# A change to a kernel

A Trainium2 kernel in raw Bass. Each change is traced through the code before it is run; then its result is given, and at the end why.

## The inputs

From the reference program:

~~~python
D_MODEL = 2048
BATCH = 1
SEQ = 512
DEPTH = 1
GMLP_CHUNK = 128
GMLP_GROUPS = 4
GMLP_GROUP_DIM = 128
GMLP_WIDTH = GMLP_GROUPS * GMLP_GROUP_DIM
DN_HEADS = 8
DN_HEAD_DIM = 128
DN_WIDTH = DN_HEADS * DN_HEAD_DIM
DN_CONV = 4
DN_CHUNK = 64
XA_HEADS = 4
XA_HEAD_DIM = 128
XA_WIDTH = XA_HEADS * XA_HEAD_DIM
N_MEM = 256
MIX_WIDTH = GMLP_WIDTH + DN_WIDTH + XA_WIDTH
EPS = 1e-6
SEG_WIDTHS = (GMLP_WIDTH, GMLP_WIDTH, GMLP_WIDTH,
              DN_WIDTH, DN_WIDTH, DN_WIDTH, DN_WIDTH, DN_HEADS, DN_HEADS,
              XA_WIDTH, XA_WIDTH)
IN_WIDTH = sum(SEG_WIDTHS)
SPLIT_POINTS = tuple(sum(SEG_WIDTHS[:i + 1]) for i in range(len(SEG_WIDTHS) - 1))
CHUNK = 64
Q_BLOCK = 128
HEAD_DIM = 128
D_MIX = D_MODEL
D_SB = D_MIX // 2
D_CH = D_MIX - D_SB
N_HEADS_SB = D_SB // HEAD_DIM
N_HEADS_CH = D_CH // HEAD_DIM
LEFT_CHUNKS = 8
BAND = LEFT_CHUNKS + 1
REL_CLIP = 256
N_REL = REL_CLIP + CHUNK
D_IN = 4 * D_SB + 4 * D_CH
NORM_EPS = 1e-6
NEG_BIG = -1e30
def setup_inputs(seed=0):
    out = dict(first_inputs(seed))
    for name, value in second_inputs(seed + 1).items():
        if name != "x":
            out[name + "_2"] = value
    return out
def setup_inputs(seed=0):
    import zlib
    import numpy as np
    out = dict(_drawn_inputs(seed))
    spreads = {}
    factors = {'gmlp_ln_g': 4.169,
     'gmlp_ln_b': 3.996,
     'gmlp_bs': 3.055,
     'mem_norm_g': 8.0,
     'norm_g_2': 6.546,
     'q_norm_g_2': 8.0,
     'k_norm_g_2': 8.0,
     'rel_bias_2': 8.0}
    for name, (base, spread) in spreads.items():
        noise = np.random.default_rng([zlib.crc32(name.encode()), seed]).standard_normal(out[name].shape)
        drawn = base * np.exp(spread * noise) if base else spread * noise
        out[name] = __import__('jax').numpy.asarray(drawn.astype(out[name].dtype))
    for name, factor in factors.items():
        out[name] = (out[name] * factor).astype(out[name].dtype)
    return out
~~~

## The kernel

This version passes the check below. Parts that the changes do not touch are left out, as marked.

~~~python
from contextlib import ExitStack
import numpy as np
import concourse.bass as bass
from concourse import mybir
P = 128
S = 512
D = 2048
KT = D // P
NB = S // P
EPS = 1e-6
SCALE = float(P) ** -0.5
NEG = -1e30
GM, DN, XA, MEM = 4, 8, 4, 256
SILU_FLOOR = -40.0
GELU_CUBE = 0.044715
GELU_SLOPE = 2.0 * (2.0 / 3.141592653589793) ** 0.5
U_MEM = 0
U_AB = U_MEM + 2 * XA
U_V = U_AB + 1
U_X = U_V + GM
U_DN = U_X + 2 * XA
U_ZU = U_DN + 4 * DN
U_O1 = U_ZU + 2 * GM
# ... lines 24 to 29 stand in the diff
C_LN, C_MEM, C_FIN, C_LN2 = 0, KT, 2 * KT, 3 * KT
C_GG, C_GB = 4 * KT, 4 * KT + GM
C_CONV = C_GB + GM
# ... lines 33 to 35 left out
C_ALL = C_DT + DN
# ... lines 37 to 41 left out
class Steps:
    def __init__(self, eng, sem):
        self.eng, self.sem, self.base, self.n = eng, sem, 0, 0
    def then(self, ins):
        self.n += 1
        ins.then_inc(self.sem, 1)
        self.eng.wait_ge(self.sem, self.base + self.n)
    def enter(self, i, per):
        self.start, self.per = self.n + self.base, per
        self.base, self.n = self.start + i * per, 0
    def leave(self, times):
        assert self.n == self.per, (self.n, self.per)
        self.base, self.n = self.start + times * self.per, 0
def build(nc, w, xT, memT, consts, params, ws_t, bs_b, rel, x1_dram, outT):
    with ExitStack() as ctx:
# ... lines 57 to 60 left out
        big = sb("big", [P, KT * S])
# ... lines 62 to 64 left out
        scratch = sb("scratch", [P, 33 * S])
        cst = sb("cst", [P, len(CONSTS) * P])
        par = sb("par", [P, C_ALL])
# ... lines 68 to 72 left out
        pb = [ctx.enter_context(nc.psum_tensor(f"pb{i}", [P, S], F32)) for i in range(6)]
        def tl(i, n=1):
            return scratch[:, i * S:(i + n) * S]
        C = {n: cst[:, i * P:(i + 1) * P] for i, n in enumerate(CONSTS)}
        m_hi, m_lo = act_lo[:, 0:KT * MEM], act_lo[:, KT * MEM:2 * KT * MEM]
        Y, E, SS, SQ = tl(0), tl(1), tl(2), tl(3)
        GV, VTOK = tl(4, 4), tl(12, 4)
        MK, MV = tl(16, 2), tl(18, 2)
        GZ = tl(20)
        CQ, CZ, PM, PT = tl(20), tl(21), tl(22, 2), tl(24, 2)
        MVI = tl(26)[:, 0:2 * P]
        GSQ, GR, GMEAN = tl(24, 4), tl(28), tl(29)
        QT, KTT, VT, SZ = tl(20), tl(21), tl(22), tl(23)
        GSEL, BSEL, EG, DEC, KB, AT, AI, KBG, KDEC = (tl(i) for i in range(24, 33))
# ... lines 87 to 93 stand in the diff
        MEMRAW, MR, XR = tl(4, 8), tl(12), tl(13)
        wsT, bsb = tl(30), tl(31)
        def blk(a, c, n=1):
            return a[:, c * P:(c + n) * P]
        def v3(a):
            return a.rearrange("p (c t) -> p c t", t=P)
        UP = [0, 512, 896, 1152]
        UN = [S - P * b for b in range(NB)]
        DO = [0, 128, 384, 768]
        DNN = [P * (b + 1) for b in range(NB)]
        names = """consts_in cst_in par_in mem_in x_in w_in0 w_in1 hi lo unit evac act_hi act_lo
            mem_sq mem_acc mem_ss mem_r x_sq x_acc x_ss x_r x_n
            mv_tok mv_ps mixed
            dve_steps act_steps pool_steps
            ab_rows ab_ps ab_tok ab_exp ab_ln ab_alog ab_g ab_cum ab_beta ab_e ab_fin ab_gc
            ge_sq ge_t ge_sig gv_done z_y z_sig
# ... lines 110 to 116 stand in the diff
            g_y g_sig b_sq b_ss b_r b_n b_v b_vps b_vtok b_bias b_sc b_add b_max b_exp b_p b_tp b_pt b_o b_bfree
            o2_x0 o2_x1 o2_xf o2_st0 o2_st1 init""".split()
        sem = {n: ctx.enter_context(nc.semaphore(n)) for n in names}
# ... lines 120 to 122 left out
        def _(sp):
# ... lines 124 to 127 left out
            with sp.Fori(0, (U_END - 3) // 2) as i:
                for slot in range(2):
                    sp.wait_ge(sem["hi"], 8 * i + 4 * slot + 4)
                    sp.wait_ge(sem["lo"], 8 * i + 4 * slot + 4)
                    load(2 * i + 2 + slot, slot)
            sp.wait_ge(sem["hi"], 4 * (U_END - 2))
            sp.wait_ge(sem["lo"], 4 * (U_END - 2))
            load(U_END - 1, 0)
        @block.gpsimd
        def _(pool):
            def sel(h):
                nc.gpsimd.tensor_copy(v3(GSEL), gate_v["g"][:, :, bass.ds(h, 1)].broadcast_to([P, NB, P]))
                nc.gpsimd.tensor_copy(v3(BSEL), gate_v["beta"][:, :, bass.ds(h, 1)].broadcast_to([P, NB, P])).then_inc(sem["sel"], 1)
            nc.gpsimd.memset(SQ, 0.0).then_inc(sem["x_acc"], 1)
            for k in range(KT):
                pool.wait_ge(sem["x_sq"], k + 1)
                pool.wait_ge(sem["x_acc"], k + 1)
                nc.gpsimd.tensor_tensor(SQ, SQ, tl(k % 2), ALU.add).then_inc(sem["x_acc"], 1)
# ... lines 146 to 149 left out
                pool.wait_ge(sem["at"], h + 1)
                for k in range(LEVELS):
                    if k >= 2:
                        pool.wait_ge(sem["xy"], LEVELS * h + k - 1)
                    nc.gpsimd.tensor_tensor(v3(blk(ML, NB * (k % 2), NB)), v3(AT),
                                            C[f"level{k}"].rearrange("p (c t) -> p c t", c=1).broadcast_to([P, NB, P]),
                                            ALU.mult).then_inc(sem["m_lvl"], 1)
# ... lines 157 to 159 left out
                    pool.wait_ge(sem["bb"], h + 1)
# ... lines 161 to 166 left out
                    pool.wait_ge(sem["mixed"], M1)
# ... lines 168 to 170 left out
                    pool.wait_ge(sem["evac"], 2 * i + (U_O1 + s + 1))
# ... lines 172 to 174 left out
                pool.wait_ge(sem["evac"], U_O1 + KT - 1 + s)
# ... lines 176 to 181 left out
            pool.wait_ge(sem["mixed"], M1 + 2 * DN)
# ... lines 183 to 186 left out
                    pool.wait_ge(sem["evac"], 2 * i + (U_O2 + s + 1))
# ... lines 188 to 190 left out
                pool.wait_ge(sem["evac"], U_O2 + KT - 1 + s)
# ... lines 192 to 195 left out
        def _(act):
            st = Steps(act, sem["act_steps"])
            A = nc.scalar.activation
            def hi(u, slot):
                act.wait_ge(sem[f"w_in{slot}"], 8 * (u - slot) + 16)
                if not isinstance(u, int) or u >= 2:
                    act.wait_ge(sem["unit"], u - 1)
                for q in range(4):
                    c = slice(q * S, (q + 1) * S)
                    A(w_hi[slot][:, c], raw[slot][:, c], ACT.Copy).then_inc(sem["hi"], 1)
            def sigmoid(ready, n, done):
                act.wait_ge(sem[ready], n)
                st.then(A(E, SS, ACT.Exp, scale=-1.0))
                st.then(A(E, E, ACT.Ln, bias=1.0))
                A(E, E, ACT.Exp, scale=-1.0).then_inc(sem[done], 1)
            def rsqrt(dst, src, scale, ready, n, done):
                act.wait_ge(sem[ready], n)
# ... lines 213 to 219 stand in the diff
            act.dma_start(MEMRAW, memT).then_inc(sem["mem_in"], 16)
            act.dma_start(cst[:, :], consts).then_inc(sem["cst_in"], 16)
            act.wait_ge(sem["init"], 1)
            hi(0, 0)
            act.wait_ge(sem["par_in"], 16)
            act.wait_ge(sem["mem_in"], 16)
            act.dma_start(big[:, :].rearrange("p (k t) -> p k t", t=S), xT.rearrange("k p t -> p k t")).then_inc(sem["x_in"], 16)
            act.dma_start(wsT[:, :], ws_t).then_inc(sem["consts_in"], 16)
            act.dma_start(bsb[:, :], bs_b).then_inc(sem["consts_in"], 16)
            for k in range(KT):
                c = slice(k * MEM, (k + 1) * MEM)
                A(m_hi[:, c], MEMRAW[:, c], ACT.Copy, scale=par[:, C_MEM + k:C_MEM + k + 1]).then_inc(sem["act_hi"], 1)
            hi(1, 1)
            for k in range(KT // 2):
                if k >= 2:
                    act.wait_ge(sem["mem_acc"], k - 1)
# ... lines 236 to 250 stand in the diff
            hi(U_AB + 1, (U_AB + 1) % 2)
            act.wait_ge(sem["ab_exp"], 1)
            st.then(A(gate["t"][:, :], gate["t"][:, :], ACT.Exp, scale=-1.0))
            A(gate["t"][:, :], gate["t"][:, :], ACT.Ln, bias=1.0).then_inc(sem["ab_ln"], 1)
            A(small[:, 0:DN], par[:, C_ALOG:C_ALOG + DN], ACT.Exp).then_inc(sem["ab_alog"], 1)
            A(gate["beta"][:, :], gate["beta"][:, :], ACT.Exp, scale=-1.0).then_inc(sem["ab_beta"], 1)
# ... lines 257 to 259 left out
            A(gate["ekd"][:, :], gate["t"][:, :], ACT.Exp).then_inc(sem["ab_e"], 1)
            hi(U_V + 1, (U_V + 1) % 2)
            def gelu(u, n):
                act.wait_ge(sem["evac"], u + 1)
                A(SQ, Y, ACT.Square).then_inc(sem["ge_sq"], 1)
                act.wait_ge(sem["ge_t"], n)
                st.then(A(E, SQ, ACT.Exp, scale=-GELU_SLOPE))
                st.then(A(E, E, ACT.Ln, bias=1.0))
                A(E, E, ACT.Exp, scale=-1.0).then_inc(sem["ge_sig"], 1)
# ... lines 269 to 275 left out
            with act.Fori(0, XA) as i:
# ... lines 277 to 288 left out
                A(PT[:, 0:S], pb[2][:, :], ACT.Copy).then_inc(sem["x_pt"], 1)
                act.wait_ge(sem["x_tp"], 2 * i + 2)
                A(PT[:, S:2 * S], pb[3][:, :], ACT.Copy).then_inc(sem["x_pt"], 1)
                hi(2 * i + U_X + 3, (U_X + 1) % 2)
                sigmoid("xz_y", i + 1, "xz_sig")
                st.leave(XA)
            def tables(h):
                act.wait_ge(sem["gb"], h + 1)
                A(EG, pb[4][:, :], ACT.Exp).then_inc(sem["eg"], 1)
# ... lines 298 to 303 stand in the diff
                act.wait_ge(sem["nk_ps"], h + 1)
                A(NK, pb[4][:, :], ACT.Copy, scale=-1.0).then_inc(sem["nk"], 1)
            def new_values(h):
                for c in range(NB):
                    act.wait_ge(sem["vn_ps"], NB * h + c + 1)
                    A(VN, pb[1][:, 0:P], ACT.Copy).then_inc(sem["vn"], 1)
            def out_norm(h):
                act.wait_ge(sem["o_ps"], h + 1)
                A(OSQ, pb[5][:, :], ACT.Square).then_inc(sem["o_sq"], 1)
                rsqrt(OR, pb[0][:, :], 1.0 / P, "o_ss", h + 1, "o_r")
            def none():
# ... lines 315 to 326 left out
            def z_unit(g, pre, mid1, mid2=none):
                u0 = U_ZU
                pre()
                hi(2 * g + u0 + 2, u0 % 2)
                mid1()
                sigmoid("z_y", g + 1, "z_sig")
                mid2()
            def u_unit(g, pre=none, mid1=none):
                u0 = U_ZU + 1
                pre()
                hi(2 * g + u0 + 2, u0 % 2)
                mid1()
                gelu(2 * g + u0, GM + g + 1)
# ... lines 340 to 362 left out
            with act.Fori(1, DN) as h:
# ... lines 364 to 372 left out
                st.leave(DN - 1)
            last = DN - 1
            z_unit(0, levels(last, 2), levels(last, 3))
# ... lines 376 to 391 stand in the diff
                    n = 2 * i + j + 1
                    hi(2 * i + u0 + 2, u0 % 2)
                    act.wait_ge(sem["evac"], 2 * i + (u0 + 1))
                    act.wait_ge(sem["o1_acc"], n)
                    x1 = big[:, bass.ds((2 * i + j) * S, S)]
                    A(SQ, x1, ACT.Square)
                    A(SS, x1, ACT.Square, scale=par[:, bass.ds(2 * i + j + C_FIN, 1)]).then_inc(sem["o1_sq"], 1)
            act.wait_ge(sem["unit"], U_D2)
            with act.Fori(0, KT) as k:
                t = bass.ds(k * S, S)
                A(act_hi[:, t], big[:, t], ACT.Copy, scale=g2[:, bass.ds(k, 1)]).then_inc(sem["act_hi"], 1)
            rsqrt(R1, pb[0][:, :], 1.0 / D, "o1_ss", 1, "o1_r1")
            rsqrt(R12, R12, 1.0 / D, "o1_t", 1, "o1_r2")
            with act.Fori(0, DN) as h:
# ... lines 406 to 426 left out
                for j in range(2):
                    next_hi(4 + j)
                    act.wait_ge(sem["evac"], u + (5 + j))
                    A(SQ, Y, ACT.Square).then_inc(sem["b_sq"], 1)
                    rsqrt(E, pb[5][:, :], 1.0 / P, "b_ss", 2 * h + j + 1, "b_r")
                for c in range(NB):
                    pc = PB[:, DO[c]:DO[c] + DNN[c]]
                    act.wait_ge(sem["b_max"], NB * h + c + 1)
                    A(pc, pc, ACT.Exp, bias=small[:, c:c + 1], accum_out=small[:, 4 + c:5 + c]).then_inc(sem["b_exp"], 1)
                next_hi(6)
                act.wait_ge(sem["b_vps"], h + 1)
                A(VBTOK, pb[4][:, :], ACT.Copy).then_inc(sem["b_vtok"], 1)
# ... lines 439 to 446 stand in the diff
            with act.Fori(0, KT) as k:
                operand_hi(k)
            with act.Fori(0, KT // 2 - 1) as i:
# ... lines 450 to 453 left out
        def _(dve):
            st = Steps(dve, sem["dve_steps"])
            V = nc.vector
            def lo(u, slot):
                for q in range(4):
                    dve.wait_ge(sem["hi"], 4 * u + (q + 1))
                    c = slice(q * S, (q + 1) * S)
                    V.tensor_tensor(w_lo[slot][:, c], raw[slot][:, c], w_hi[slot][:, c].bitcast(F32), ALU.subtract)\
                        .then_inc(sem["lo"], 1)
# ... lines 463 to 469 stand in the diff
                return mask.rearrange("p (c t) -> p c t", c=1).broadcast_to([P, NB, P])
            V.memset(eps[:, :], EPS).then_inc(sem["init"], 1)
            st.then(V.memset(SS, 0.0))
            lo(0, 0)
            dve.wait_ge(sem["par_in"], 16)
            for k in range(KT):
                c = slice(k * MEM, (k + 1) * MEM)
                dve.wait_ge(sem["act_hi"], k + 1)
                V.scalar_tensor_tensor(m_lo[:, c], MEMRAW[:, c], par[:, C_MEM + k:C_MEM + k + 1], m_hi[:, c].bitcast(F32),
                                       ALU.mult, ALU.subtract).then_inc(sem["act_lo"], 1)
            lo(1, 1)
            for k in range(KT // 2):
                dve.wait_ge(sem["mem_sq"], k + 1)
                V.tensor_tensor(SS, SS, tl(k % 2), ALU.add).then_inc(sem["mem_acc"], 1)
# ... lines 484 to 486 left out
            dve.wait_ge(sem["consts_in"], 32)
            st.then(V.tensor_tensor(g2[:, :], par[:, C_FIN:C_FIN + KT], par[:, C_LN2:C_LN2 + KT], ALU.mult))
            for u in range(8):
# ... lines 490 to 493 left out
                if u % 2 == 0:
                    V.tensor_tensor(MK[:, n * MEM:(n + 1) * MEM], bank[0][:, 0:MEM], MR[:, 0:MEM], ALU.mult)\
                        .then_inc(sem["evac"], 1)
                else:
                    V.tensor_tensor(SS[:, 0:MEM], bank[1][:, 0:MEM], MR[:, 0:MEM], ALU.mult).then_inc(sem["evac"], 1)
                if u < 7:
                    lo(u + 2, u % 2)
# ... lines 501 to 512 stand in the diff
            unit(U_AB)
            V.tensor_copy(SS, bank[U_AB % 2][:, :]).then_inc(sem["evac"], 1)
            dve.wait_ge(sem["ab_ps"], 1)
            rows = v3(pb[0][:, :])
# ... lines 517 to 538 left out
            def gelu(u, slot, n, dst, mid=None):
                unit(u)
                V.tensor_copy(Y, bank[slot][:, :]).then_inc(sem["evac"], 1)
                dve.wait_ge(sem["ge_sq"], n)
                st.then(V.tensor_scalar(SQ, SQ, GELU_CUBE, 1.0, ALU.mult, ALU.add))
                st.then(V.tensor_tensor(SQ, SQ, Y, ALU.mult))
                V.tensor_scalar(SQ, SQ, SILU_FLOOR / GELU_SLOPE, None, ALU.max).then_inc(sem["ge_t"], 1)
                if mid:
                    mid()
                dve.wait_ge(sem["ge_sig"], n)
                st.then(V.tensor_tensor(dst, Y, E, ALU.mult))
# ... lines 550 to 553 left out
                V.tensor_tensor(dst, bank[slot][:, :], E, ALU.mult).then_inc(sem["evac"], 1)
                dve.wait_ge(sem["evac"], u + 1)
# ... lines 556 to 562 left out
            with dve.Fori(0, XA) as i:
# ... lines 564 to 567 left out
                V.tensor_scalar(CQ, bank[U_X % 2][:, :], SCALE, None, ALU.mult).then_inc(sem["evac"], 1)
# ... lines 569 to 573 left out
                st.then(V.reciprocal(small[:, 4:8], small[:, 4:8]))
                pm = PM.rearrange("p (c m) -> p c m", m=MEM)
                V.tensor_tensor(pm, pm, small[:, 4:8].rearrange("p (c m) -> p c m", m=1).broadcast_to([P, NB, MEM]),
                                ALU.mult).then_inc(sem["x_p"], 1)
# ... lines 578 to 584 stand in the diff
            st.then(V.tensor_scalar(GMEAN, pb[2][:, :], 1.0 / (GM * P), None, ALU.mult))
            for g in range(GM):
                v = blk(GV, NB * g, NB)
                V.tensor_tensor(v, v, GMEAN, ALU.subtract).then_inc(sem["ln_c"], 1)
            dve.wait_ge(sem["ln_r"], 1)
            for g in range(GM):
                v = blk(GV, NB * g, NB)
                st.then(V.tensor_tensor(v, v, GR, ALU.mult))
                V.tensor_scalar(v, v, par[:, C_GG + g:C_GG + g + 1], par[:, C_GB + g:C_GB + g + 1], ALU.mult, ALU.add)\
                    .then_inc(sem["ln_v"], 1)
# ... lines 595 to 601 stand in the diff
            def dn_unit(h, j, pre=none, mid1=none, mid2=none):
                u0 = U_DN + j
                u = 4 * h + u0
                lo(u + 2, u0 % 2)
# ... lines 606 to 613 left out
                V.scalar_tensor_tensor(Y[:, 3:], b[:, :S - 3], tap(0), Y[:, 3:], ALU.mult, ALU.add).then_inc(sem["evac"], 1)
                dve.wait_ge(sem["evac"], u + 1)
# ... lines 616 to 638 left out
                V.tensor_tensor(SZ, b, E, ALU.mult).then_inc(sem["evac"], 1)
                dve.wait_ge(sem["evac"], u + 1)
                scaled(h)
                level(h, 1)
            def z_unit(g, pre=none, mid1=none, mid2=none):
                u0 = U_ZU
                u = 2 * g + u0
                lo(u + 2, u0 % 2)
                pre()
                unit(u)
                b = bank[u0 % 2][:, :]
                V.tensor_scalar(SS, b, SILU_FLOOR, None, ALU.max).then_inc(sem["z_y"], 1)
                mid1()
                dve.wait_ge(sem["z_sig"], g + 1)
                V.tensor_tensor(GZ, b, E, ALU.mult).then_inc(sem["evac"], 1)
                dve.wait_ge(sem["evac"], u + 1)
                mid2()
            def u_unit(g, pre=none, mid=None):
                u0 = U_ZU + 1
                u = 2 * g + u0
                lo(u + 2, u0 % 2)
# ... lines 660 to 666 stand in the diff
                dve.wait_ge(sem["bb"], h + 1)
                V.tensor_tensor(KB, KTT, pb[2][:, :], ALU.mult).then_inc(sem["kb"], 1)
                dve.wait_ge(sem["eg"], h + 1)
# ... lines 670 to 672 left out
                ins.then_inc(sem["dec_in"], 1)
                dve.wait_ge(sem["dec_e"], h + 1)
                st.then(V.tensor_tensor(v3(DEC), v3(DEC), chunks(C["tri_from"]), ALU.mult))
            def matrices(h):
                dve.wait_ge(sem["kk"], 2 * h + 1)
                V.tensor_tensor(AT, pb[3][:, :], DEC, ALU.mult).then_inc(sem["at"], 1)
                dve.wait_ge(sem["kk"], 2 * h + 2)
                V.tensor_tensor(AI, pb[4][:, :], DEC, ALU.mult).then_inc(sem["ai"], 1)
                V.tensor_tensor(QG, QT, EG, ALU.mult).then_inc(sem["qg"], 1)
            def scaled(h):
                def col(name):
                    return gate_v[name][:, :, bass.ds(h, 1)].broadcast_to([P, NB, P])
                dve.wait_ge(sem["tp"], 2 * h + 1)
                V.tensor_tensor(v3(KBG), v3(pb[5][:, :]), col("ebg"), ALU.mult)
                V.tensor_tensor(v3(KDEC), v3(pb[5][:, :]), col("ekd"), ALU.mult)
                dve.wait_ge(sem["tp"], 2 * h + 2)
                V.tensor_tensor(v3(VB), v3(pb[1][:, :]), col("beta"), ALU.mult).then_inc(sem["kbg"], 1)
            def level(h, k):
                n = LEVELS * h + (k + 1)
                if k == 0:
                    dve.wait_ge(sem["m_lvl"], n)
                    V.tensor_tensor(v3(YI), chunks(C["ident"]), v3(blk(ML, 0, NB)), ALU.subtract)
                    dve.wait_ge(sem["u_sb"], n)
                    V.tensor_tensor(v3(XI), chunks(C["ident"]), v3(UI), ALU.subtract).then_inc(sem["xy"], 1)
# ... lines 697 to 704 stand in the diff
                    if c == 0:
                        V.tensor_copy(ST, pb[3][:, 0:P]).then_inc(sem["st"], 1)
                    else:
                        V.scalar_tensor_tensor(ST, ST, gate["egl"][:, bass.ds(h + DN * c, 1)], pb[3][:, 0:P],
                                               ALU.mult, ALU.add).then_inc(sem["st"], 1)
                    dve.wait_ge(sem["st"], (NB - 1) * h + c + 1)
# ... lines 711 to 717 stand in the diff
            dn_unit(0, 2, mid2=lambda: tables(0))
            z_of_head(0)
            with dve.Fori(1, DN) as h:
                st.enter(h - 1, 3 * 3 + 1 + 1)
# ... lines 722 to 726 left out
                st.leave(DN - 1)
            last = DN - 1
            z_unit(0, lambda: level(last, 2), mid2=lambda: level(last, 3))
# ... lines 730 to 742 stand in the diff
                for j in range(2):
                    u0 = U_O1 + j
                    n = 2 * i + j + 1
                    lo(2 * i + u0 + 2, u0 % 2)
                    unit(2 * i + u0)
                    dve.wait_ge(sem[f"o1_x{j}"], 16 * i + 16)
                    V.tensor_tensor(big[:, bass.ds((2 * i + j) * S, S)], bank[u0 % 2][:, :], blk(XIN, NB * j, NB), ALU.add)\
                        .then_inc(sem["evac"], 1)
# ... lines 751 to 753 left out
                    V.tensor_tensor(ACC2, ACC2, SS, ALU.add).then_inc(sem["o1_acc"], 1)
# ... lines 755 to 767 left out
            with dve.Fori(0, DN) as h:
# ... lines 769 to 772 left out
                def next_lo(j):
                    lo(u + j + 2, slot(j))
                def gate_silu(j, n, dst):
                    unit(u + j)
# ... lines 777 to 782 stand in the diff
                    unit(u + j)
                    V.scalar_tensor_tensor(dst, bank[slot(j)][:, :], SCALE if j == 0 else 1.0, R12, ALU.mult, ALU.mult)\
                        .then_inc(sem["evac"], 1)
                    next_lo(j)
                dve.wait_ge(sem["a_vps"], h + 1)
                V.tensor_copy(VATOK, pb[4][:, :]).then_inc(sem["a_vtok"], 1)
                for b in range(NB):
# ... lines 790 to 792 left out
                    V.tensor_tensor(spb[:, 0:P], spb[:, 0:P], C["strict"], ALU.mult).then_inc(sem["a_sp"], 1)
# ... lines 794 to 799 left out
                for j in range(2):
                    unit(u + 4 + j)
                    V.tensor_tensor(Y, bank[slot(4 + j)][:, :], R12, ALU.mult).then_inc(sem["evac"], 1)
# ... lines 803 to 805 left out
                        V.tensor_tensor(big[:, bass.ds(h * S, S)], pb[4][:, :], SGA, ALU.mult).then_inc(sem["mixed"], 1)
                        dve.wait_ge(sem["mixed"], 2 * h + (M1 + 1))
# ... lines 808 to 811 left out
                    else:
                        V.scalar_tensor_tensor(KBN, Y, par[:, C_KG:C_KG + 1], E, ALU.mult, ALU.mult).then_inc(sem["b_n"], 1)
                dve.wait_ge(sem["b_bias"], 16 * h + 16)
                st.then(V.memset(BIAS[0:64, S - 64:S], NEG))
                for c in range(NB):
                    pc = PB[:, DO[c]:DO[c] + DNN[c]]
                    dve.wait_ge(sem["b_sc"], NB * h + c + 1)
                    V.tensor_tensor(pc, pb[c][:, 0:DNN[c]], BIAS[:, S - DNN[c]:S], ALU.add).then_inc(sem["b_add"], 1)
# ... lines 820 to 822 left out
                V.tensor_tensor(VBT, bank[slot(6)][:, :], R12, ALU.mult).then_inc(sem["evac"], 1)
                next_lo(6)
                for c in range(NB):
                    pc = PB[:, DO[c]:DO[c] + DNN[c]]
# ... lines 827 to 833 stand in the diff
                dve.wait_ge(sem["mixed"], 2 * h + (M1 + 2))
                st.leave(DN)
            with dve.Fori(0, KT) as k:
                operand_lo(k, 4 * KT)
            def out_tile(i, j, more=True):
# ... lines 839 to 843 left out
                dve.wait_ge(sem["evac"], 2 * i + u0)
# ... lines 845 to 849 left out
                    .then_inc(sem["evac"], 1)
# ... lines 851 to 860 left out
        def _(pe):
            def mm(out, a, b, start=True, stop=True, skip=False):
                return nc.tensor.matmul(out, a, b, start=start, stop=stop, skip_group_check=skip)
            def tp(out, a):
                return nc.tensor.transpose(out, a, C["ident"])
            def gemm(u, slot, k0=0, k1=KT, before=None, mem=False):
                out = bank[slot][:, 0:MEM] if mem else bank[slot][:, :]
                if k0 == 0 and not mem:
                    pe.wait_ge(sem["evac"], u - 1)
                for k in range(k0, k1):
                    if k % 4 == 0:
                        pe.wait_ge(sem["hi"], 4 * u + (k // 4 + 1))
                        pe.wait_ge(sem["lo"], 4 * u + (k // 4 + 1))
# ... lines 874 to 880 left out
                    mm(out, wh, ah, k == 0, False)
                    mm(out, wh, al, False, False)
# ... lines 883 to 890 stand in the diff
                    pe.wait_ge(sem["mem_acc"], KT // 2 + 1)
                    mm(pb[0][:, 0:MEM], C["ones"], SS[:, 0:MEM]).then_inc(sem["mem_ss"], 1)
                pe.wait_ge(sem["evac"], 2 * i + 2)
                for b in range(2):
# ... lines 895 to 906 stand in the diff
            pe.wait_ge(sem["mv_tok"], XA)
            for c in range(NB):
                ins = tp(pb[0][:, c * P:(c + 1) * P], blk(SS, c))
# ... lines 910 to 914 left out
            mm(pb[0][:, n:2 * n], C["ones"], gate["g"][:, :]).then_inc(sem["ab_cum"], 1)
# ... lines 916 to 925 left out
                pe.wait_ge(sem["evac"], u + 1)
# ... lines 927 to 942 left out
                mm(pb[0][:, :], C["ones"], SQ).then_inc(sem["dn_ss"], 1)
# ... lines 944 to 965 left out
            for g in range(GM):
                pe.wait_ge(sem["ln_tok"], g + 1)
                if g == 0:
                    pe.wait_ge(sem["mixed"], XA)
# ... lines 970 to 978 left out
            def gate_rows(h):
                pe.wait_ge(sem["sel"], h + 1)
                for c in range(NB):
# ... lines 982 to 988 stand in the diff
                pe.wait_ge(sem["dec_in"], h + 1)
                for c in range(NB):
                    ins = mm(pb[3][:, c * P:(c + 1) * P], blk(KTT, c), blk(KB, c))
                ins.then_inc(sem["kk"], 1)
                for c in range(NB):
                    ins = mm(pb[4][:, c * P:(c + 1) * P], blk(KTT, c), blk(QT, c))
                ins.then_inc(sem["kk"], 1)
            def transposes(h):
                pe.wait_ge(sem["mixed"], h + XA)
                for c in range(NB):
                    ins = tp(pb[5][:, c * P:(c + 1) * P], blk(KTT, c))
                ins.then_inc(sem["tp"], 1)
                pe.wait_ge(sem["dn_n"], 3 * h + 3)
                for c in range(NB):
                    ins = tp(pb[1][:, c * P:(c + 1) * P], blk(VT, c))
                ins.then_inc(sem["tp"], 1)
            def level_u(h, k):
# ... lines 1006 to 1022 stand in the diff
                pe.wait_ge(sem["kbg"], h + 1)
                for c in range(NB):
                    ins = mm(pb[4][:, c * P:(c + 1) * P], blk(KBG, c), blk(YI, c))
                ins.then_inc(sem["nk_ps"], 1)
            def new_values(h, c):
                v = pb[1][:, 0:P]
                if c:
                    pe.wait_ge(sem["st"], (NB - 1) * h + c)
                else:
                    pe.wait_ge(sem["nk"], h + 1)
# ... lines 1033 to 1048 left out
                mm(pb[0][:, :], C["ones"], OSQ).then_inc(sem["o_ss"], 1)
# ... lines 1050 to 1108 left out
            mm(pb[0][:, :], C["ones"], ACC1).then_inc(sem["o1_ss"], 1)
            mm(pb[1][:, :], C["ones"], ACC2).then_inc(sem["o1_ss"], 1)
            with pe.Fori(0, DN) as h:
                u = 8 * h + U_D2
                def d2(j, k0=0, k1=KT):
                    gemm(u + j, (U_D2 + j) % 2, k0, k1, before=3 * KT if j == 0 else None)
# ... lines 1115 to 1118 left out
                pe.wait_ge(sem["evac"], u + 3)
                for c in range(NB):
                    ins = tp(pb[4][:, c * P:(c + 1) * P], blk(VA, c))
                ins.then_inc(sem["a_vps"], 1)
# ... lines 1123 to 1139 stand in the diff
                    ins = mm(pb[4][:, b * P:S], blk(VATOK, b), WB[:, UP[b]:UP[b] + UN[b]], b == 0, b == NB - 1, skip=True)
                ins.then_inc(sem["a_o"], 1)
                d2(4, 12)
                for j in range(2):
                    d2(5 + j, 0, 8)
                    pe.wait_ge(sem["b_sq"], 2 * h + j + 1)
                    mm(pb[5][:, :], C["ones"], SQ).then_inc(sem["b_ss"], 1)
                    d2(5 + j, 8, 12)
                    if j == 1:
                        pe.wait_ge(sem["b_n"], 2 * h + 2)
                        for c in range(NB):
                            mm(pb[c][:, 0:DNN[c]], blk(QB, c), KBN[:, 0:DNN[c]]).then_inc(sem["b_sc"], 1)
                    d2(5 + j, 12)
                d2(7, 0, 6)
                pe.wait_ge(sem["evac"], u + 7)
                pe.wait_ge(sem["mixed"], 2 * h + (M1 + 1))
# ... lines 1156 to 1177 left out
    return np.concatenate([m[n].astype(np.float32) for n in CONSTS], axis=1)
def kernel(**inputs):
# ... lines 1180 to 1182 left out
    def tiles(m):
        return m.reshape(KT, P, -1, P).transpose(2, 1, 0, 3).reshape(-1, P, KT * P)
    w1 = f["w_in"][0]
    gm, dn, xa = GM * P, DN * P, XA * P
    at = np.cumsum([0, gm, gm, gm, dn, dn, dn, dn, DN, DN, xa, xa])
    gu, gv_, gz, dq, dk, dv, dz, da, db, cq, cz = (w1[:, at[i]:at[i + 1]] for i in range(11))
# ... lines 1189 to 1191 left out
    def interleave(*parts):
        t = [tiles(p) for p in parts]
        return np.stack(t, axis=1).reshape(-1, P, KT * P)
    kv = f["w_mem_kv"][0]
# ... lines 1196 to 1202 stand in the diff
        return v.reshape(-1, P).T
    conv = f["conv_w"][0].reshape(4, 3, DN, P).transpose(3, 2, 1, 0).reshape(P, DN * 3 * 4)
    params = np.concatenate([
# ... lines 1206 to 1224 left out
    x1 = nc.dram_tensor("x1", (KT, P, S), F32, kind="Internal").ap()
# ... lines 1226 to 1229 left out
~~~

## The check

Each version is built for the chip and then run in the instruction-level simulator with its race detector on. The run must end, and the outputs must be finite and agree with the reference within bounds. A version can fail by a data race, a semaphore race, a deadlock, NaN or inf, wrong values, a read of memory that it has not written, or a refusal by the build. The simulator fills memory that was never written with NaN and refuses most reads of bytes that still belong to an earlier tile.

## Change 1, to the kernel above

~~~diff
--- before.py
+++ after.py
@@ -24,6 +24,7 @@
 U_D2 = U_O1 + KT
 U_O2 = U_D2 + 8 * DN
 U_END = U_O2 + KT
+X_PART = {4: range(0, 5), 5: range(5, 10), 6: range(10, KT)}
 M1 = XA + DN
 CONSTS = ["ident", "ones", "tri_from", "neg_tri", "neg_ones", "strict", "hide"] + [f"level{k}" for k in range(7)]
 LEVELS = 7
@@ -87,7 +88,7 @@
         VB, QG, XI, YI, UI = (tl(i) for i in range(4, 9))
         ML, NK, VN, ST, OSQ, OR = tl(9, 2), tl(11), tl(12)[:, 0:P], tl(15)[:, 0:P], tl(13), tl(14)
         QA, KA, VA, VATOK, SGA = (tl(i) for i in range(4, 9))
-        LB, SPB, WB = tl(9, 3), tl(12, 3), tl(15, 3)
+        LB, SPB, WB = (scratch[:, i * S:i * S + NB * (NB + 1) // 2 * P] for i in (9, 12, 15))
         QB, KBN, VBT, VBTOK, SGB, BIAS = (tl(i) for i in range(18, 24))
         PB, PTB = tl(24, 3), tl(27, 3)
         ACC1, ACC2, R1, R12, XIN, X2, OUTS = tl(4), tl(5), tl(32), tl(31), tl(6, 2), tl(8), tl(10, 2)
@@ -110,7 +111,7 @@
             ln_m1 ln_c ln_sq ln_m2 ln_r ln_v ln_tp ln_tok sp_w sp_o sp_done gated
             x_sc x_max x_exp x_p x_tp x_pt x_o xz_y xz_sig
             dn_y dn_sig dn_s dn_sq dn_ss dn_r dn_n
-            sel gb eg bb kb dec_in dec_e dec_m kk at ai tp kbg m_lvl x1 y1 u_ps u_sb w_ps xy nk_ps nk
+            sel gb eg bb kb dec_in dec_e dec_m kk at ai tp kbg m_lvl y_ps u_ps u_sb w_ps xy nk_ps nk
             vn_ps vn o_ps s_ps st o_sq o_ss o_r qg m_free
             o1_x0 o1_x1 o1_sq o1_acc o1_st o1_ss o1_r1 o1_t o1_r2 o1_r12 o1_n
             a_q a_k a_v a_vps a_vtok a_z a_abs a_l a_sp a_cum a_diag a_w a_o
@@ -213,7 +214,7 @@
                 st.then(A(dst, src, ACT.Ln, bias=eps[:, 0:1], scale=scale))
                 A(dst, dst, ACT.Exp, scale=-0.5).then_inc(sem[done], 1)
             def operand_hi(k, n=S):
-                t = bass.ds(k * n, n)
+                t = bass.ds(k * n, n) if not isinstance(k, int) else slice(k * n, (k + 1) * n)
                 A(act_hi[:, t], big[:, t], ACT.Copy).then_inc(sem["act_hi"], 1)
             act.preload_act_table_set("natural_log_exp_and_others")
             act.dma_start(par[:, :], params).then_inc(sem["par_in"], 16)
@@ -236,15 +237,17 @@
                 A(tl(k % 2), MEMRAW[:, k * S:(k + 1) * S], ACT.Square).then_inc(sem["mem_sq"], 1)
             rsqrt(MR[:, 0:MEM], pb[0][:, 0:MEM], 1.0 / D, "mem_ss", 1, "mem_r")
             act.wait_ge(sem["x_in"], 16)
-            for u in range(6):
-                hi(u + 2, u % 2)
+            for u in range(7):
+                if u < 6:
+                    hi(u + 2, u % 2)
                 if u < 4:
                     for k in range(4 * u, 4 * u + 4):
                         act.wait_ge(sem["x_acc"] if k >= 2 else sem["mem_acc"], k if k >= 2 else KT // 2)
                         A(tl(k % 2), big[:, k * S:(k + 1) * S], ACT.Square).then_inc(sem["x_sq"], 1)
-                elif u == 5:
-                    rsqrt(XR, pb[1][:, :], 1.0 / D, "x_ss", 1, "x_r")
-                    with act.Fori(0, KT) as k:
+                else:
+                    if u == 4:
+                        rsqrt(XR, pb[1][:, :], 1.0 / D, "x_ss", 1, "x_r")
+                    for k in X_PART[u]:
                         act.wait_ge(sem["x_n"], k + 1)
                         operand_hi(k)
             hi(U_AB, U_AB % 2)
@@ -298,6 +301,9 @@
                 act.wait_ge(sem["dec_in"], h + 1)
                 A(DEC, DEC, ACT.Exp).then_inc(sem["dec_e"], 1)
             def level(h, k):
+                if k >= 2:
+                    act.wait_ge(sem["y_ps"], (LEVELS - 2) * h + (k - 1))
+                    A(YI, pb[4][:, :], ACT.Copy)
                 act.wait_ge(sem["u_ps"], LEVELS * h + k + 1)
                 A(UI, pb[2][:, :], ACT.Copy).then_inc(sem["u_sb"], 1)
             def negated_keys(h):
@@ -376,16 +382,24 @@
             u_unit(0, levels(last, 4), levels(last, 5))
             z_unit(1, levels(last, 6), states(last), lambda: out_norm(last))
             u_unit(1)
-            with act.Fori(GM // 2, GM) as g:
-                st.enter(g - GM // 2, 4)
-                z_unit(g, none, none)
-                u_unit(g)
-                st.leave(GM // 2)
+            z_unit(GM - 2, none, none)
+            u_unit(GM - 2)
+            z_unit(GM - 1, none, none)
+            act.wait_ge(sem["evac"], U_O1)
+            A(SQ, Y, ACT.Square).then_inc(sem["ge_sq"], 1)
             act.wait_ge(sem["mixed"], M1)
-            act.wait_ge(sem["gated"], GM)
-            act.wait_ge(sem["unit"], U_O1)
-            with act.Fori(0, KT) as k:
+            for k in range(3):
                 operand_hi(k)
+            act.wait_ge(sem["ge_t"], 2 * GM)
+            st.then(A(E, SQ, ACT.Exp, scale=-GELU_SLOPE))
+            st.then(A(E, E, ACT.Ln, bias=1.0))
+            A(E, E, ACT.Exp, scale=-1.0).then_inc(sem["ge_sig"], 1)
+            act.wait_ge(sem["gated"], GM - 1)
+            for k in range(3, KT):
+                if k == KT - 1:
+                    act.wait_ge(sem["gated"], GM)
+                operand_hi(k)
+            hi(U_O1 + 1, (U_O1 + 1) % 2)
             with act.Fori(0, KT // 2) as i:
                 for j in range(2):
                     u0 = U_O1 + j
@@ -439,8 +453,8 @@
                 for b in range(NB):
                     act.wait_ge(sem["b_tp"], NB * h + b + 1)
                     A(PTB[:, UP[b]:UP[b] + UN[b]], pb[b][:, 0:UN[b]], ACT.Copy).then_inc(sem["b_pt"], 1)
+                sigmoid("g_y", 2 * h + 2, "g_sig")
                 next_hi(7)
-                sigmoid("g_y", 2 * h + 2, "g_sig")
                 st.leave(DN)
             act.wait_ge(sem["mixed"], M1 + 2 * DN)
             act.wait_ge(sem["unit"], U_O2)
@@ -463,7 +477,7 @@
             def unit(u):
                 dve.wait_ge(sem["unit"], u + 1)
             def operand_lo(k, before):
-                t = bass.ds(k * S, S)
+                t = bass.ds(k * S, S) if not isinstance(k, int) else slice(k * S, (k + 1) * S)
                 dve.wait_ge(sem["act_hi"], k + (before + 1))
                 V.tensor_tensor(act_lo[:, t], big[:, t], act_hi[:, t].bitcast(F32), ALU.subtract).then_inc(sem["act_lo"], 1)
             def chunks(mask):
@@ -501,12 +515,12 @@
                 if u % 2:
                     dve.wait_ge(sem["mv_ps"], n + 1)
                     V.tensor_copy(v3(MV)[:, n::XA, :], v3(pb[0][:, 0:MEM])).then_inc(sem["mv_tok"], 1)
-                if u == 5:
+                if u == 4:
                     dve.wait_ge(sem["x_r"], 1)
-                    with dve.Fori(0, KT) as k:
-                        x = big[:, bass.ds(k * S, S)]
-                        V.scalar_tensor_tensor(x, x, par[:, bass.ds(k + C_LN, 1)], XR, ALU.mult, ALU.mult)\
-                            .then_inc(sem["x_n"], 1)
+                for k in X_PART.get(u, ()):
+                    x = big[:, k * S:(k + 1) * S]
+                    V.scalar_tensor_tensor(x, x, par[:, C_LN + k:C_LN + k + 1], XR, ALU.mult, ALU.mult)\
+                        .then_inc(sem["x_n"], 1)
             with dve.Fori(0, KT) as k:
                 operand_lo(k, KT)
             lo(U_AB + 1, (U_AB + 1) % 2)
@@ -578,7 +592,7 @@
                 lo(u + 3, (U_X + 1) % 2)
                 silu(u + 1, (U_X + 1) % 2, "xz_y", "xz_sig", i + 1, CZ)
                 dve.wait_ge(sem["x_o"], i + 1)
-                V.tensor_tensor(big[:, bass.ds((i + GM + DN) * S, S)], pb[4][:, :], CZ, ALU.mult).then_inc(sem["mixed"], 1)
+                V.tensor_tensor(big[:, bass.ds((i + DN) * S, S)], pb[4][:, :], CZ, ALU.mult).then_inc(sem["mixed"], 1)
                 dve.wait_ge(sem["mixed"], i + 1)
                 st.leave(XA)
             dve.wait_ge(sem["ln_m1"], 1)
@@ -595,7 +609,7 @@
             V.tensor_tensor(v3(wsT[:, :]), v3(wsT[:, :]), chunks(C["tri_from"]), ALU.mult).then_inc(sem["sp_w"], 1)
             for g in range(GM):
                 dve.wait_ge(sem["sp_o"], g + 1)
-                V.tensor_tensor(v3(big[:, g * S:(g + 1) * S]), v3(pb[4 + g % 2][:, :]), chunks(blk(bsb[:, :], g)), ALU.add)\
+                V.tensor_tensor(v3(big[:, (M1 + g) * S:(M1 + g + 1) * S]), v3(pb[4 + g % 2][:, :]), chunks(blk(bsb[:, :], g)), ALU.add)\
                     .then_inc(sem["sp_done"], 1)
             def none():
                 pass
@@ -660,7 +674,7 @@
                 pre()
                 gelu(u, u0 % 2, GM + g + 1, Y, mid)
                 st.then(V.tensor_tensor(Y, Y, GZ, ALU.mult))
-                t = big[:, bass.ds(g * S, S)] if not isinstance(g, int) else big[:, g * S:(g + 1) * S]
+                t = big[:, bass.ds((g + M1) * S, S)] if not isinstance(g, int) else big[:, (M1 + g) * S:(M1 + g + 1) * S]
                 V.tensor_tensor(t, t, Y, ALU.mult).then_inc(sem["gated"], 1)
                 dve.wait_ge(sem["gated"], g + 1)
             def tables(h):
@@ -697,8 +711,9 @@
                     return
                 dve.wait_ge(sem["w_ps"], (LEVELS - 1) * h + k)
                 if k < LEVELS - 1:
-                    V.tensor_tensor(XI, XI, pb[3][:, :], ALU.subtract)
-                V.tensor_tensor(YI, YI, pb[4][:, :], ALU.subtract).then_inc(sem["xy"], 1)
+                    V.tensor_tensor(XI, XI, pb[3][:, :], ALU.subtract).then_inc(sem["xy"], 1)
+                else:
+                    V.tensor_tensor(YI, YI, pb[4][:, :], ALU.subtract).then_inc(sem["xy"], 1)
             def states(h):
                 for c in range(NB - 1):
                     dve.wait_ge(sem["s_ps"], (NB - 1) * h + c + 1)
@@ -711,7 +726,7 @@
             def head_out(h):
                 dve.wait_ge(sem["o_r"], h + 1)
                 st.then(V.scalar_tensor_tensor(OSQ, pb[5][:, :], par[:, C_DNG:C_DNG + 1], OR, ALU.mult, ALU.mult))
-                V.tensor_tensor(big[:, bass.ds((h + GM) * S, S)], OSQ, SZ, ALU.mult).then_inc(sem["mixed"], 1)
+                V.tensor_tensor(big[:, bass.ds(h * S, S)], OSQ, SZ, ALU.mult).then_inc(sem["mixed"], 1)
                 dve.wait_ge(sem["mixed"], h + (XA + 1))
             for j in range(2):
                 dn_unit(0, j)
@@ -730,13 +745,16 @@
             u_unit(0, lambda: level(last, 4), lambda: level(last, 5))
             z_unit(1, lambda: level(last, 6), lambda: states(last))
             u_unit(1, lambda: head_out(last))
-            with dve.Fori(GM // 2, GM) as g:
-                st.enter(g - GM // 2, 4)
-                z_unit(g)
-                u_unit(g)
-                st.leave(GM // 2)
-            with dve.Fori(0, KT) as k:
+            z_unit(GM - 2)
+            u_unit(GM - 2)
+            z_unit(GM - 1)
+            gelu(U_O1 - 1, (U_O1 - 1) % 2, 2 * GM, Y, lambda: [operand_lo(k, 2 * KT) for k in range(3)])
+            st.then(V.tensor_tensor(Y, Y, GZ, ALU.mult))
+            t = big[:, (KT - 1) * S:KT * S]
+            V.tensor_tensor(t, t, Y, ALU.mult).then_inc(sem["gated"], 1)
+            for k in range(3, KT):
                 operand_lo(k, 2 * KT)
+            lo(U_O1 + 1, (U_O1 + 1) % 2)
             V.memset(ACC1, 0.0)
             V.memset(ACC2, 0.0).then_inc(sem["o1_acc"], 1)
             with dve.Fori(0, KT // 2) as i:
@@ -777,6 +795,8 @@
                     V.tensor_tensor(dst, bank[slot(j)][:, :], R12, ALU.mult).then_inc(sem["evac"], 1)
                     dve.wait_ge(sem["evac"], u + (j + 1))
                     V.tensor_scalar(SS, dst, SILU_FLOOR, None, ALU.max).then_inc(sem["g_y"], 1)
+                    if j == 7:
+                        next_lo(7)
                     dve.wait_ge(sem["g_sig"], n)
                     st.then(V.tensor_tensor(dst, dst, E, ALU.mult))
                 for j, dst in enumerate((QA, KA, VA)):
@@ -827,7 +847,6 @@
                     dve.wait_ge(sem["b_exp"], NB * h + c + 1)
                     st.then(V.reciprocal(small[:, 4 + c:5 + c], small[:, 4 + c:5 + c]))
                     V.tensor_scalar(pc, pc, small[:, 4 + c:5 + c], None, ALU.mult).then_inc(sem["b_p"], 1)
-                next_lo(7)
                 gate_silu(7, 2 * h + 2, SGB)
                 dve.wait_ge(sem["b_o"], h + 1)
                 V.tensor_tensor(big[:, bass.ds((h + DN) * S, S)], pb[4][:, :], SGB, ALU.mult).then_inc(sem["mixed"], 1)
@@ -883,8 +902,11 @@
                     ins = mm(out, wl, ah, False, k == KT - 1)
                 if k1 == KT:
                     ins.then_inc(sem["unit"], 1)
-            def mem_pair(i, first=False):
+            def mem_pair(i, first=False, x_sum=False):
                 gemm(2 * i, 0, mem=True, before=0 if first else None)
+                if x_sum:
+                    pe.wait_ge(sem["x_acc"], KT + 1)
+                    mm(pb[1][:, :], C["ones"], SQ).then_inc(sem["x_ss"], 1)
                 gemm(2 * i + 1, 1, mem=True)
                 if first:
                     pe.wait_ge(sem["cst_in"], 16)
@@ -895,12 +917,9 @@
                     ins = tp(pb[0][:, b * P:(b + 1) * P], SS[:, b * P:(b + 1) * P])
                 ins.then_inc(sem["mv_ps"], 1)
             mem_pair(0, True)
-            with pe.Fori(1, XA - 1) as i:
-                mem_pair(i)
-            pe.wait_ge(sem["consts_in"], 32)
-            pe.wait_ge(sem["x_acc"], KT + 1)
-            mm(pb[1][:, :], C["ones"], SQ).then_inc(sem["x_ss"], 1)
-            mem_pair(XA - 1)
+            mem_pair(1)
+            mem_pair(2, x_sum=True)
+            mem_pair(3)
             gemm(U_AB, U_AB % 2, before=KT)
             gemm(U_V, U_V % 2, 0, 4)
             pe.wait_ge(sem["evac"], U_AB + 1)
@@ -982,7 +1001,7 @@
                     ins = mm(pb[4][:, c * P:(c + 1) * P], blk(GSEL, c), C["tri_from"])
                 ins.then_inc(sem["gb"], 1)
                 for c in range(NB):
-                    ins = mm(pb[2][:, c * P:(c + 1) * P], blk(BSEL, c), C["ident"])
+                    ins = tp(pb[2][:, c * P:(c + 1) * P], blk(BSEL, c))
                 ins.then_inc(sem["bb"], 1)
             def products(h):
                 pe.wait_ge(sem["kb"], h + 1)
@@ -1006,17 +1025,22 @@
                 pe.wait_ge(sem["m_lvl"], LEVELS * h + (k + 1))
                 if k:
                     pe.wait_ge(sem["xy"], LEVELS * h + k)
+                if k >= 2:
+                    for c in range(NB):
+                        ins = tp(pb[4][:, c * P:(c + 1) * P], blk(XI, c))
+                    ins.then_inc(sem["y_ps"], 1)
                 m = blk(ML, NB * (k % 2), NB)
                 for c in range(NB):
-                    x = blk(XI, c) if k else C["ident"]
-                    ins = mm(pb[2][:, c * P:(c + 1) * P], blk(m, c), x)
+                    out = pb[2][:, c * P:(c + 1) * P]
+                    ins = mm(out, blk(m, c), blk(XI, c)) if k else tp(out, blk(m, c))
                 ins.then_inc(sem["u_ps"], 1)
             def level_w(h, k):
                 pe.wait_ge(sem["u_sb"], LEVELS * h + (k + 1))
                 for c in range(NB):
                     if k < LEVELS - 1:
-                        mm(pb[3][:, c * P:(c + 1) * P], blk(YI, c), blk(UI, c))
-                    ins = mm(pb[4][:, c * P:(c + 1) * P], blk(UI, c), blk(YI, c))
+                        ins = mm(pb[3][:, c * P:(c + 1) * P], blk(YI, c), blk(UI, c))
+                    else:
+                        ins = mm(pb[4][:, c * P:(c + 1) * P], blk(UI, c), blk(YI, c))
                 ins.then_inc(sem["w_ps"], 1)
             def negated_keys(h):
                 pe.wait_ge(sem["xy"], LEVELS * (h + 1))
@@ -1123,17 +1147,14 @@
                 for b in range(NB):
                     mm(pb[b][:, 0:UN[b]], blk(KA, b), QA[:, b * P:S], True, True).then_inc(sem["a_z"], 1)
                 d2(3, 2)
-                d2(4, 0, 3)
-                for i, b in enumerate(reversed(range(NB))):
-                    pe.wait_ge(sem["a_sp"], NB * h + b + 1)
-                    if i == 0:
-                        pe.wait_ge(sem["a_sp"], NB * h + NB)
-                    ins = mm(pb[b][:, 0:UN[b]], C["neg_tri"], SPB[:, UP[b]:UP[b] + UN[b]], False, b == NB - 1, skip=True)
-                    for later in range(b + 1, NB):
-                        ins = mm(pb[b][:, (later - b) * P:UN[b]], C["neg_ones"], SPB[:, UP[later]:UP[later] + UN[later]],
-                                 False, later == NB - 1, skip=True)
+                d2(4, 0, 4)
+                pe.wait_ge(sem["a_sp"], NB * (h + 1))
+                for b in reversed(range(NB)):
+                    for key in range(b, NB):
+                        ins = mm(pb[b][:, (key - b) * P:UN[b]], C["neg_tri"] if key == b else C["neg_ones"],
+                                 SPB[:, UP[key]:UP[key] + UN[key]], False, key == NB - 1, skip=True)
                     ins.then_inc(sem["a_cum"], 1)
-                d2(4, 3, 12)
+                d2(4, 4, 12)
                 pe.wait_ge(sem["a_w"], NB * h + NB)
                 pe.wait_ge(sem["a_vtok"], h + 1)
                 for b in range(NB):
@@ -1196,7 +1217,7 @@
     w2 = f["w_in_2"][0]
     w = np.concatenate([
         interleave(kv[:, :xa], kv[:, xa:]), tiles(ab), tiles(gv_), interleave(cq, cz),
-        interleave(dq, dk, dv, dz), interleave(gz, gu), tiles(f["w_out"][0]),
+        interleave(dq, dk, dv, dz), interleave(gz, gu), tiles(np.concatenate([f["w_out"][0][gm:], f["w_out"][0][:gm]])),
         interleave(*(w2[:, i * dn:(i + 1) * dn] for i in range(8))), tiles(f["w_out_2"][0])])
     assert w.shape[0] == U_END
     def cols(v):
~~~

### Trace

1. Hunks, in order.
- 24: new `X_PART`, splitting 0..15 into 0–4, 5–9 and 10–15.
- 87: `LB, SPB, WB` shrink to 1280 columns.
- 110: semaphore names `x1 y1` become `y_ps`.
- 213, 463: `operand_hi` and `operand_lo` accept an int.
- 236 (ACT) and 501 (DVE): normalisation of x moves from u = 5 to u = 4, 5, 6 (`x_n`, `act_hi`, `hi`, `lo`).
- 298, 697, 1006: levels k ≥ 2 rebuild `YI` by transposing `XI` through `pb[4]` (`y_ps`).
- 376, 730: the last GMLP units are unrolled, and operand splits start inside the last gelu.
- 439, 777, 827: the order of `next_hi(7)`/`next_lo(7)` against the gate changes.
- 578, 595, 660, 711, 1196: slots of `big` are rotated, and so are the rows of `w_out`.
- 883, 895: `x_ss` is formed inside `mem_pair(2)`.
- 982: `bb` by transpose.
- 1123: cumulative sums regrouped.

2. Shrunk buffers. The last block starts at `UP[3]` = 1152 and has `UN[3]` = 128 columns, so it ends at 1280. `NB*(NB+1)//2*P` = 10*128 = 1280. It fits exactly.

3. ACT, early section. `U_AB` = 8 and `XA` = 4. The loop `for u in range(7)` issues `hi(u + 2, u % 2)` only for u < 6, which covers units 2..7. With `hi(0,0)` and `hi(1,1)` earlier, `hi` reaches 8*4 = 32 after the u = 5 call. The next `hi` call is `hi(U_AB, U_AB % 2)`, after the whole loop. At u = 4 ACT does `hi(6,0)`, `rsqrt(XR...)`, then k = 0..4. At u = 5 it does `hi(7,1)`, then k = 5..9. At u = 6 it makes no `hi` call; k = 10 waits `x_n` >= 11.

4. Supply of `x_ss` at u = 4. PE runs `gemm(4)`, waits `x_acc` >= 17, then issues the ones matmul into `pb[1]`. ACT has issued all 16 squares at u = 0..3, and the pool adds them. ACT's `hi(6,0)` needs `unit` >= 5, which `gemm(4)` gives without `x_ss`. The removed PE wait on `consts_in` leaves `dve.wait_ge(sem["consts_in"], 32)` on DVE, while `C["ones"]` is covered by `cst_in` in the first pair. No cycle arises here.

5. DVE, same section. The body for each u evacuates, then runs `if u < 7: lo(u + 2, u % 2)`, then the `mv_ps` copy for odd u, then `for k in X_PART.get(u, ())`. The `lo` call therefore precedes that u's part of x.
- u = 4: `lo(6,0)` waits `hi` up to 28, given by `hi(6,0)`, which precedes `rsqrt`. Then `x_n` goes to 5.
- u = 5: `lo(7,1)` waits up to 32. ACT reaches `hi(7,1)` after k = 0..4, needing `x_n` = 5, which is available. Then `x_n` goes to 10.
- u = 6: `lo(8,0)` waits `hi` >= 4*8+1 = 33 in its first quarter. Only afterwards would k = 10 raise `x_n` to 11.

6. Can `hi` reach 33 at that point? Its increments stand in ACT's `hi` helper, and unit 8 is called after the loop. ACT is in trip u = 6 at `act.wait_ge(sem["x_n"], 11)`. Only the DVE statement behind `lo(8,0)` raises `x_n` to 11. DVE waits for ACT at `hi` 33 while `hi` is 32, and ACT waits for DVE at `x_n` 11 while `x_n` is 10. The cycle closes.

7. Does the old order explain why this did not arise before? There all 16 `x_n` increments came at u = 5, after `lo(7,1)`. ACT could finish all operands and issue `hi(8,0)` before DVE needed it at u = 6. The third part now lands behind the `lo` that needs the later `hi`. PE cannot help: it writes neither semaphore.

8. Levels. At k = 2..6, `level_u` transposes `XI` to `pb[4]` and raises `y_ps` to 5h + k − 1, matching ACT's `(LEVELS - 2) * h + (k - 1)`. ACT copies to `YI`, then `UI` with `u_sb`; PE reads `YI` only after `u_sb`, with ACT a strict FIFO queue per the Trainium skill's TensorE page. At k = 6 `pb[4]` is rewritten after `u_sb`, thus after the copy. Counts agree.

9. Slots of `big`. DN goes to 0..7, XA to 8..11, GMLP to 12..15. `w_out` rows become `[gm:]` then `[:gm]`, which is dn, xa, gm. The orders match.

10. Unrolled tail. ACT's `evac` >= 61 implies unit 60 was done, so `act_hi` may be overwritten. `mixed` >= 12 covers k = 0..11, `gated` >= 3 covers k = 12..14, and `gated` >= 4 covers k = 15. DVE's `operand_lo` 0..2 wait `act_hi` 33..35, which ACT issues before its `ge_t` wait, and DVE has already raised `ge_t`. `hi(62)` and `lo(62)` follow on both engines in matching order. No second cycle here.

11. Gate at j = 7. DVE raises `g_y`, then `lo(u + 9)` waits for a `hi` that ACT issues after its sigmoid; that sigmoid needs only `g_y`. This closes.

12. Cumulative sums. One `a_sp` wait for all four blocks precedes the group, and each b still gives one `a_cum`, with the same pairs of blocks and masks. It holds.

13. Weighing. The only fault found is the ACT/DVE cycle of steps 5 and 6. It involves no timing: both queues reach those waits on every schedule, before unit 8 is split. The kernel is forecast to hang with `hi` at 32 and `x_n` at 10.

Verdict before the run: it deadlocks (chance of passing: 2 in 100).

### Result

The version deadlocked.

~~~text
DeadlockException: Deadlock detected!
simulate(): machine quiescent with 27 timeline(s) still parked — deadlock:
  core 0 I-142: parked on SemWait { wait: SyncWait { sync_type: semaphore, id: 138, ant_name: Some("ab_fin"), wait_mode: sem_ge_imm, wait_value: Some(1), wait_reg: None }, receive_overhead_ns: 8 }
  core 0 I-1653: parked on SemWait { wait: SyncWait { sync_type: semaphore, id: 107, ant_name: Some("hi"), wait_mode: sem_ge_imm, wait_value: Some(33), wait_reg: None }, receive_overhead_ns: 7 }
  core 0 I-3736: parked on SemWait { wait: SyncWait { sync_type: semaphore, id: 110, ant_name: Some("evac"), wait_mode: sem_ge_imm, wait_value: Some(8), wait_reg: None }, receive_overhead_ns: 29 }
[cut]
~~~

## Trying a fix

Steps 5 and 6 found this: I-1653, parked on `hi` >= 33, is the first quarter of `lo(8, 0)`. The `evac` >= 8 and `ab_fin` waits follow from it. Unit 8 must be split before ACT waits on `x_n` >= 11, so `hi(8, 0)` moves into trip 6.

~~~diff
--- before.py
+++ after.py
@@ -239,6 +239,5 @@
             act.wait_ge(sem["x_in"], 16)
             for u in range(7):
-                if u < 6:
-                    hi(u + 2, u % 2)
+                hi(u + 2, u % 2)
                 if u < 4:
                     for k in range(4 * u, 4 * u + 4):
@@ -251,5 +250,4 @@
                         act.wait_ge(sem["x_n"], k + 1)
                         operand_hi(k)
-            hi(U_AB, U_AB % 2)
             hi(U_AB + 1, (U_AB + 1) % 2)
             act.wait_ge(sem["ab_exp"], 1)
~~~

Trip 6 now issues `hi(8, 0)`, raising `hi` to 36 before ACT waits for `x_n` at 11. It needs `unit` >= 7, which `gemm(6)` gives without any normalised x, and removing the later call keeps four increments per unit. DVE can then finish `lo(8, 0)` and the third part. The remaining risk is a fault in later code that the hang hid, such as left-out users of the shortened buffers or the new tail; the printed counts agree. Chance of passing: 86 in 100.

The patched version passed the check.

The run confirms the cure: it passed, though not run on a chip, and no part of the change is given up. "Unit 8 must be split before ACT waits" is too strong: running DVE's trip-6 `X_PART` loop before its `lo(8, 0)` would also break the cycle. That the `ab_fin` wait follows is a guess at left-out lines. "Without any normalised x" holds only for what `gemm(6)` reads: PE reaches it behind `evac` >= 6, which DVE raises after trip 4's part of x. That part does not need unit 8, so no cycle comes of it. No hunk was tested alone.

## Why change 1 failed

The rule, read from the code, is that each queue stops at a wait until it is met, so two queues hang when each waits for an increment that stands behind the other's wait. Before the change, all the `x_n` increments stood ahead of the `lo` that needs unit 8. A chip would hang too: the debugging page of the Trainium skill names unsatisfiable semaphore waits as a cause. Not run on a chip.

The trace in hindsight. The forecast was right. Steps 5 and 6 decided it; the message confirms the wait for `hi` 33, while `x_n` is not printed. Step 8 leaned on ACT's FIFO for the `YI` copy, which has no increment of its own; what the page gives for it is queue order. The patched version keeps the level, slot, tail, gate and cumulative-sum edits, so its run settles those doubts for the simulator only. Step 13's claim that every schedule hangs follows from the two program orders.

To carry over. When work inside a software-pipelined loop is spread over more trips, write out each engine's order of waits and increments for the last new trip, and check that no engine waits there for a split which the other issues only behind a wait for something that the first engine does later. A split issued after the loop is harmless where no such wait stands before it, as in the code before the change.
